# A change to a kernel

A Trainium2 kernel in raw Bass. Each change is traced through the code before it is run; then its result is given, and at the end why.

## The inputs

From the reference program:

~~~python
D_MODEL = 1024
BATCH = 1
SEQ = 256
DEPTH = 2
HEAD_DIM = 64
N_MIXERS = 4
GROUP_WIDTH = D_MODEL // N_MIXERS
N_HEADS = GROUP_WIDTH // HEAD_DIM
ROPE_THETA = 10000.0
EPS = 1e-6
Q_BLOCK = 128
NEG_INF = -1e30
NSA_CMP_LEN = 32
NSA_CMP_STRIDE = 16
NSA_SLC_LEN = 64
NSA_TOP_N = 16
NSA_WINDOW = 512
NSA_FORCED_LOCAL = 2
DIFF_HALF = HEAD_DIM // 2
MLSTM_CHUNK = 64
MLSTM_CONV = 4
DILATED_PATTERNS = ((128, 1), (512, 4), (2048, 16))
DILATED_PAD = 2048
D_FF = ((8 * D_MODEL + 3 * 256 - 1) // (3 * 256)) * 256
IN_SPLITS = (
    GROUP_WIDTH,
    HEAD_DIM, HEAD_DIM,
    HEAD_DIM, HEAD_DIM,
    HEAD_DIM, HEAD_DIM,
    3 * N_HEADS,
    GROUP_WIDTH, GROUP_WIDTH, GROUP_WIDTH,
    GROUP_WIDTH, GROUP_WIDTH,
    N_HEADS, N_HEADS, GROUP_WIDTH,
    GROUP_WIDTH, GROUP_WIDTH, GROUP_WIDTH,
)
D_IN = sum(IN_SPLITS)
DEPTH_2 = 4
N_MIXERS_2 = 3
N_RET = len(range(0, DEPTH_2, N_MIXERS_2))
N_CF = len(range(1, DEPTH_2, N_MIXERS_2))
RET_HEADS = 4
RET_CHUNK = 128
def setup_inputs(seed=0):
    out = dict(first_inputs(seed))
    for name, value in second_inputs(seed + 1).items():
        if name != "x":
            out[name + "_2"] = value
    return out
def setup_inputs(seed=0):
    import zlib
    import numpy as np
    out = dict(_drawn_inputs(seed))
    spreads = {}
    factors = {'mlstm_norm': 2.957,
     'cf_b_pw1_2': 6.452,
     'cf_b_dw_2': 3.1,
     'cf_ln_b_2': 7.535,
     'cf_b_pw2_2': 4.303}
    for name, (base, spread) in spreads.items():
        noise = np.random.default_rng([zlib.crc32(name.encode()), seed]).standard_normal(out[name].shape)
        drawn = base * np.exp(spread * noise) if base else spread * noise
        out[name] = jnp.asarray(drawn.astype(out[name].dtype))
    for name, factor in factors.items():
        out[name] = (out[name] * factor).astype(out[name].dtype)
    return out
~~~

## The kernel

This version passes the check below. Parts that the changes do not touch are left out, as marked.

~~~python
import math
from contextlib import ExitStack
import numpy as np
import concourse.bass as bass
from concourse import mybir
from concourse.alu_op_type import AluOpType as ALU
F32 = mybir.dt.float32
FR = mybir.dt.float32r
I32 = mybir.dt.int32
ACT = mybir.ActivationFunctionType
AX = mybir.AxisListType
P = 128
S = 256
DM = 1024
DIN = 2964
FF1 = 2816
FF2 = 4096
EPS = 1e-6
LN_EPS = 1e-5
NEG = -1e30
# ... lines 21 to 27 stand in the diff
C_BQ, C_BK, C_BV, C_CU, C_CV, C_CI, C_CO = 652, 908, 1164, 1420, 1676, 1932, 1940
C_DQ, C_DK, C_DV = 2196, 2452, 2708
T_AQ, T_KC, T_VC, T_KS, T_KW, T_AR, T_BQ, T_BK, T_DQ, T_DK, T_MQ, T_MK = 0, 2, 3, 4, 5, 6, 8, 10, 12, 14, 12, 14
V_L = 314
V_NM, V_NF, V_CW, V_CB, V_PK, V_PV, V_WQ, V_WK = 0, 8, 16, 24, 26, 42, 58, 186
V_NG = 2 * V_L
V_GN = V_NG + 64
V_B1 = V_GN + 32
V_DW = V_B1 + 16
V_BD = V_DW + 248
V_LG = V_BD + 8
V_LB = V_LG + 8
# ... lines 40 to 63 left out
    def put(at, a):
        a = np.asarray(a, np.float32).reshape(2, P, -1)
        k[:, at:at + 2 * a.shape[2]] = a.transpose(1, 0, 2).reshape(P, -1)
# ... lines 67 to 97 left out
class Queue:
    def __init__(self, sem):
        self.sem, self.count, self.ops = sem, 0, []
    def __call__(self, fn, *after, inc=True):
        if inc:
            self.count += 1
        self.ops.append((fn, after, self.sem if inc else None, 1))
        return (self.sem, self.count)
    def dma(self, fn, sem, value, *after):
        self.ops.append((fn, after, sem, 16))
        return (sem, value)
    def issue(self, eng):
        seen = {}
        for fn, after, sem, n in self.ops:
# ... lines 112 to 120 left out
            if sem is not None:
# ... lines 122 to 125 left out
    def get(self):
        return self.idle.pop(0)
    def put(self, i, *tokens):
        self.idle.append((i, tokens))
def build(nc, A):
    ctx = ExitStack()
    with ctx:
        def sb(name, shape, dt=F32, c=ctx):
            return c.enter_context(nc.sbuf_tensor(name, shape, dt))
        sem = lambda name: ctx.enter_context(nc.semaphore(name))
        s_pe, s_act, s_dve, s_pool = sem("s_pe"), sem("s_act"), sem("s_dve"), sem("s_pool")
# ... lines 137 to 140 left out
        PE, SA, DV, PO, SP = Queue(s_pe), Queue(s_act), Queue(s_dve), Queue(s_pool), Queue(None)
# ... lines 142 to 144 left out
        X = sb("X", [P, 2, DM])
        AH = sb("AH", [P, 8, S], FR)
        AL = sb("AL", [P, 8, S], FR)
        VT = sb("VT", [P, 8, S])
        XS = sb("XS", [P, 2, DM])
        VEC = sb("VEC", [P, NV])
# ... lines 151 to 158 stand in the diff
        G = AR[:, 0:2 * DM].rearrange("p (a n) -> p a n", a=2)
        st_at = [0]
# ... lines 161 to 167 stand in the diff
        rD, rW, rH = Ring(3), Ring(2), Ring(2)
        ID = KC[:, K_ID:K_ID + P]
# ... lines 170 to 180 left out
        def bc(ap, axis, n):
            a = ap.unsqueeze(axis)
            shape = list(a.shape)
            shape[axis] = n
            return a.to_broadcast(shape)
        t_x = SP.dma(lambda e: e.dma_start(X[:, :, :], A["x"].rearrange("(t p) d -> p t d", p=P)), s_x, 16)
        t_vec = SP.dma(lambda e: e.dma_start(VEC[:, :], A["vec"]), s_vec, 16)
        t_const = SP.dma(lambda e: e.dma_start(KC[:, :], A["const"][:, 0:K_DM]), s_const, 16)
        t_row = SP.dma(lambda e: e.dma_start(ROW[:, :], A["row"][0:1, 0:2 * R_L].to_broadcast([P, 2 * R_L])), s_row, 16)
        t_ones = PO(lambda e: e.memset(ONES[:, :], 1.0))
        t_mh = PO(lambda e: e.memset(MH[:, :], -0.5))
# ... lines 192 to 212 left out
        for i in range(4):
# ... lines 214 to 226 left out
            else:
                for col in (1024, 2048, 0, 1536, 2560, 512):
                    matrix(A["sc_w_in"][0], col, 512, DM)
                for nb in range(2):
                    matrix(A["sc_w_out"][0], nb * 512, 512, DM)
            for b in range(9):
# ... lines 233 to 238 stand in the diff
        hl_free = {}
        ready = {}
        state = {"load": 0, "conv": 0, "use": 0}
# ... lines 242 to 259 left out
        def convert_next():
            c = state["conv"]
            if c >= len(chunks):
                return
            state["conv"] += 1
            src, kt, n = chunks[c]
            if isinstance(src, list):
                hl_free[c] = hl_free.get(c - NHL, ())
                return
            r, h, m = raw[c % NRAW], c % NHL, kt * n
            loaded = loaded_at[c]
            free = hl_free.get(c - NHL, ())
            th = SA(lambda e: e.activation(wh[h][:, 0:m], r[:, 0:m], ACT.Copy), loaded, *free)
            tl = DV(lambda e: e.tensor_tensor(wl[h][:, 0:m], r[:, 0:m], wh[h][:, 0:m].bitcast(F32), ALU.subtract), loaded, th, *free)
            raw_free[c] = (th, tl)
            ready[c] = (th, tl)
            while state["load"] < len(chunks) and state["load"] - NRAW in raw_free:
                load_next()
        for _ in range(NRAW):
            load_next()
        for _ in range(2):
            convert_next()
        def use():
            if isinstance(chunks[state["use"]][0], list):
                state["use"] += 1
                convert_next()
            c = state["use"]
            state["use"] += 1
            _, kt, n = chunks[c]
            view = lambda t: t[c % NHL][:, 0:kt * n].rearrange("p (k n) -> p k n", k=kt)
            return c, kt, n, view(wh), view(wl), ready[c]
        def rows_times(acth, actl, nk, after, seed=None):
            for out in rows_steps(acth, actl, nk, after, seed):
                pass
            return out
        def rows_steps(acth, actl, nk, after, seed=None):
            slot, free = rD.get()
            ps = psD[slot]
            k0 = 0
            if seed is not None:
# ... lines 300 to 322 stand in the diff
                c, kt, n, H_, L_, got = use()
                for k in range(kt):
                    kk = k0 + k
                    for f in range(n // P):
                        o = ps[:, f // 2, (f % 2) * S:(f % 2) * S + S]
                        h, lo = H_[:, k, f * P:(f + 1) * P], L_[:, k, f * P:(f + 1) * P]
                        a, b = acth[:, kk, :], actl[:, kk, :]
                        first = kk == 0 and f % 2 == 0
                        w = tuple(got) + tuple(free) + tuple(after(kk))
                        PE(lambda e, o=o, w_=h, m=a, s_=first: e.matmul(o, w_, m, start=s_, stop=False, skip_group_check=True), *w, inc=False)
                        PE(lambda e, o=o, w_=h, m=b: e.matmul(o, w_, m, start=False, stop=False, skip_group_check=True), inc=False)
                        last = k == kt - 1 and f == n // P - 1
                        tok = PE(lambda e, o=o, w_=lo, m=a, z=kk == nk - 1: e.matmul(o, w_, m, start=False, stop=z, skip_group_check=True), inc=last)
# ... lines 336 to 342 stand in the diff
            w = tuple(got) + tuple(after)
            for k in range(kt):
# ... lines 345 to 352 left out
        def open_rows():
            (a, fa), (b, fb) = rD.get(), rD.get()
# ... lines 355 to 360 stand in the diff
            rH.put(x, tok)
        def get_wide():
            if rD.idle:
# ... lines 364 to 376 left out
        def split(hi, lo, src, *after):
            th = SA(lambda e: e.activation(hi, src, ACT.Copy), *after)
            tl = DV(lambda e: e.tensor_tensor(lo, src, hi.bitcast(F32), ALU.subtract), th, *after)
            return th, tl
        def rstd_of(ss, n, scale, eps, *after):
            ms, r = stat(n), stat(n)
            t = DV(lambda e: e.tensor_scalar(ms, ss, scale, eps, ALU.mult, ALU.add), *after)
            return r, PO(lambda e: e.tensor_tensor(r, ms, MH[:, 0:n], ALU.pow), t, t_mh)
# ... lines 385 to 400 left out
        vt_free = [[(), ()], [(), ()]]
        xs_free = [(), ()]
        def vt_wait():
            return tuple(x for y in vt_free for z in y for x in z)
        def vt_set(*tokens):
            for t in range(2):
# ... lines 407 to 451 stand in the diff
        prev_pe = ()
        def first_layer(l, xr, prev_pe):
# ... lines 454 to 456 left out
            Z = asb([P, 2, DIN])
            FT = asb([P, 16, S])
            CU = asb([P, 2, S + 4])
# ... lines 460 to 462 left out
            GBT = asb([P, H, S])
            BLK = [GBT[:, 2 * i:2 * i + 2, :].rearrange("p a (b n) -> p (a b) n", b=8) for i in range(2)]
            KB = Z[:, 0, C_CU:C_CU + S].rearrange("p (j n) -> p j n", j=2)
# ... lines 466 to 472 stand in the diff
            DNL = asb([P, 64])
            LM = UC[:, 0, 0:64]
            TM = UC[:, 0, :]
# ... lines 476 to 482 left out
            vt_in = vt_wait()
# ... lines 484 to 486 left out
            o_done = [[], []]
            k = {}
            def z_stream():
# ... lines 490 to 496 stand in the diff
                    rD.put(slot, ta, td)
                    k["z", col] = (ta, td)
                act_free[0] = (tok,)
# ... lines 500 to 523 left out
            def rope(a, dim, cc, sn, ns, *after):
                nh = a.shape[2]
                hf = dim // 2
                tmp = VF[:, 0:2 * nh * dim].rearrange("p (t h d) -> p t h d", t=2, h=nh)
# ... lines 528 to 534 stand in the diff
                k["rope"] = t_
                return t_
            def heads(col, nh, dim):
# ... lines 538 to 583 left out
            def softmax(t, q, kx, scale, bias, count, after):
# ... lines 585 to 600 left out
                if count is not None:
                    c_ = bc(KC[:, count + t * S:count + t * S + n], 1, H)
                    t4 = DV(lambda e: e.tensor_tensor(e_, e_, c_, ALU.mult), t3)
# ... lines 604 to 609 left out
            def values(col):
                return lambda kt, h: Z[:, kt, col + (h // 2) * P:col + (h // 2) * P + P]
# ... lines 612 to 619 stand in the diff
            lv = ROW[:, rb + R_LAM:rb + R_LAM + 128].rearrange("p (a c d) -> p a c d", a=2, c=2)
# ... lines 621 to 625 left out
            t_lam = DV(lambda e: e.scalar_tensor_tensor(lam, le[:, 0:1], lam_init, le[:, 1:2], ALU.add, ALU.subtract), t1)
# ... lines 627 to 656 left out
            def gates_prep():
# ... lines 658 to 677 left out
                t_f = DV(lambda e: e.tensor_copy(sg[:, 4], psW[w][:, 0:8].rearrange("p (t g) -> p t g", t=2)), tok)
                rW.put(w, t_f)
# ... lines 680 to 689 stand in the diff
                    tok = (tok,)
# ... lines 691 to 787 left out
                            t_c = DV(lambda e, w=w, q=q: e.tensor_copy(CS[0:32, 0, q * 64:(q + 1) * 64], psW[w][0:32, 0:64]), tok, k["qk"])
# ... lines 789 to 841 left out
                    k["oa", t] = DV(lambda e, t=t, a3=a3, cf=cf: e.tensor_tensor(osl(t, 0), a3, bc(cf, 2, 64), ALU.mult), tok, t1, *ofree)
                    rW.put(w, k["oa", t])
            def shared_keys(t, gi, ktile, vcol):
# ... lines 845 to 847 left out
                tz = DV(lambda e: e.tensor_tensor(in_order(cf), in_order(rz), by_pair(gate[:, t, 4 * gi + 4:4 * gi + 8]), ALU.mult), tz, k["gate"])
                yield from until(("oa", t), "qk")
                w, av, tok, rds = yield from weighted(t, e_, te, lambda kt, h: Z[:, kt, vcol:vcol + P])
# ... lines 851 to 860 stand in the diff
                for c in range(2):
                    sub = lambda tile: (lambda h: FT[(h % 2) * 64 + c * 32:(h % 2) * 64 + c * 32 + 32, tile + h // 2, :])
                    x, e_, te, rz, tz = yield from softmax(t, sub(T_BQ), sub(T_BK), 32.0 ** -0.5, K_CB, None, (k["b"],))
                    if c == 1:
                        tz = DV(lambda e, rz=rz: e.tensor_scalar(rz, rz, lam, None, ALU.mult), tz, t_lam)
                    w, av, tok, rds = yield from weighted(t, e_, te, values(C_BV))
                    rE.put(x, *rds)
# ... lines 868 to 877 stand in the diff
            def dilated(t):
                yield from until("d")
                x, e_, te, rz, tz = yield from softmax(t, lambda h: half(T_DQ, h), lambda h: half(T_DK, h), 0.125, K_DB, K_DC, (k["d"],))
# ... lines 881 to 891 left out
            together(z_stream(), tasks, WIDTH)
# ... lines 893 to 902 stand in the diff
            blocks, g_ready = [], {}
            first_free = vt_wait()
            nblk = -(-FF1 // 512)
# ... lines 906 to 917 stand in the diff
                    blocks.append(hidden(g4, nf, t1))
                    g_ready[b] = blocks[b][2]
                    act_free[0] = (tok,)
                if b:
# ... lines 922 to 933 stand in the diff
        for l in range(2):
            xr, prev_pe = first_layer(l, xr, prev_pe)
        gcount = [0, 0]
        def gains(G, i, src, *after):
            gcount[i] += 1
            return SP.dma(lambda e: e.dma_start(G[:, i, :], src.to_broadcast([P, DM])), s_g[i], 16 * gcount[i], *after)
# ... lines 940 to 971 stand in the diff
            kind, j = i % 3, i // 3
            def load_gains(*after):
                return gains(G, 0, A["norm_g"][i, 1:2, :], *g_free[0], *after), gains(G, 1, A["norm_g"][i, 3:4, :], *g_free[1], *after)
# ... lines 975 to 978 left out
            if kind == 0:
# ... lines 980 to 997 left out
                for dst, turn in ((SI, 0.0), (CO, 0.25)):
# ... lines 999 to 1007 left out
                    t1 = SA(lambda e, dst=dst: e.activation(dst[:, :], rr, ACT.Sin), t1)
                t_cs = t1
# ... lines 1010 to 1016 stand in the diff
                    t2 = DV(lambda e, p4=p4, b4=b4, SI=SI: e.tensor_tensor(b4, p4, bc(SI[:, :], 1, 4), ALU.mult), tok)
                    put_wide(slot, t2)
                    D = (QT if nb < 2 else KT)[:, (nb % 2) * 4:(nb % 2) * 4 + 4, :]
# ... lines 1020 to 1023 left out
                for h in range(H):
                    for s_ in range(2):
# ... lines 1026 to 1030 left out
                        m = slice(0, 256) if s_ == 0 else slice(256, 384)
                        t_pt = DV(lambda e, w=w, h=h, n=n, m=m, PT=PT, DMK=DMK: e.tensor_tensor(PT[:, h, m], psW[w][:, 0:n], DMK[:, h, m], ALU.mult), tok, t_dm)
# ... lines 1033 to 1039 stand in the diff
                t_v = (ta, t_v)
                acc, accfree = open_rows()
# ... lines 1042 to 1048 stand in the diff
                    for t in range(2):
                        w, free = rW.get()
# ... lines 1051 to 1064 left out
                def transposed_head(h):
# ... lines 1066 to 1068 left out
                    for t in range(2):
# ... lines 1070 to 1074 left out
                        tv.append(DV(lambda e, w=w, t=t, g=g: e.tensor_tensor(v4[:, :, t * P:(t + 1) * P], psW[w].rearrange("p (i n) -> p i n", i=4), g, ALU.mult), tp, *wait))
# ... lines 1076 to 1089 left out
            elif kind == 1:
                msb([P, 2, DM])
                HP = msb([P, 8, S + 30])
                HC = msb([P, 8, S])
# ... lines 1094 to 1146 stand in the diff
                    seeds[0] += 1
                    for t in range(2):
                        PE(lambda e, t=t, nb=nb: e.matmul(ps[:, t, :], ONES[0:1, :], B2[:, nb * 512:(nb + 1) * 512], start=True, stop=False), t_b2, *free, inc=False)
            else:
                msb([P, 2, DM])
                U = msb([P, 8, S + 2])
                CV = msb([P, 8, S])
                t_z = PO(lambda e, U=U: e.memset(U[:, :, 0:2], 0.0), *base)
                cr = {}
# ... lines 1156 to 1162 stand in the diff
                    ta = SA(lambda e, v4=v4, p4=p4: e.activation(v4, p4, ACT.Copy), tok, *vfree)
                    put_wide(slot, ta)
# ... lines 1165 to 1179 left out
                for b in range(2):
                    v4, t1 = cr[b]
# ... lines 1182 to 1188 stand in the diff
                for nb in range(2):
                    slot, ps, tok, _ = rows_times(xh, xl, nk, m_after, seed)
# ... lines 1191 to 1194 left out
            act_ready = norm_to_act(xr, V_NG + 16 * i + 8)
            acc, accfree = open_rows()
# ... lines 1197 to 1203 stand in the diff
                    t1 = SA(lambda e, r4=r4, p4=p4: e.activation(r4, p4, ACT.Relu), tok, *(first_free if b < 2 else blocks[b - 2][2]))
                    put_wide(slot, t1)
# ... lines 1206 to 1222 left out
        SP.ops.append((lambda e: e.wait_ge(s_out, 32), (), None, 0))
# ... lines 1224 to 1282 left out
~~~

## The check

Each version is built for the chip and then run in the instruction-level simulator with its race detector on. The run must end, and the outputs must be finite and agree with the reference within bounds. A version can fail by a data race, a semaphore race, a deadlock, NaN or inf, wrong values, a read of memory that it has not written, or a refusal by the build. The simulator fills memory that was never written with NaN and refuses most reads of bytes that still belong to an earlier tile.

## Change 1, to the kernel above

~~~diff
--- before.py
+++ after.py
@@ -21,7 +21,7 @@
 H = 4
 NRAW = 4
 NHL = 3
-WIDTH = 4
+WIDTH = 6
 CH = 2048
 ZB = ((1420, 512), (1932, 264), (0, 512), (512, 396), (908, 512), (2196, 512), (2708, 256))
 C_AQ, C_KC, C_VC, C_KS, C_VS, C_KW, C_VW, C_AG = 0, 256, 320, 384, 448, 512, 576, 640
@@ -151,8 +151,9 @@
         KC = sb("KC", [P, K_DM])
         ROW = sb("ROW", [P, 2 * R_L])
         ONES = sb("ONES", [P, P])
-        MH = sb("MH", [P, S])
-        ST = sb("ST", [P, 896])
+        MH = sb("MH", [P, 8])
+        DG = sb("DG", [P, 2, P])
+        ST = sb("ST", [P, 888])
         HH = [sb(f"HH{i}", [P, 4, S], FR) for i in range(2)]
         HL = [sb(f"HL{i}", [P, 4, S], FR) for i in range(2)]
         AR = sb("AR", [P, 16384])
@@ -161,7 +162,7 @@
         def stat(n):
             a = st_at[0]
             st_at[0] += n
-            assert st_at[0] <= 896
+            assert st_at[0] <= 888
             return ST[:, a:a + n]
         psD = [ctx.enter_context(nc.psum_tensor(f"psD{i}", [P, 2, 512], F32)) for i in range(4)]
         psW = [psD[3][:, i, :] for i in range(2)]
@@ -233,6 +234,7 @@
                 if b < 8:
                     matrix(A["mlp_w1"][i], b * 512, 512, DM)
                 rows(A["mlp_w2"][i], (b - 1) * 512, 512)
+        by_t = {}
         raw_free = {}
         raw_count = [0] * NRAW
         loaded_at = {}
@@ -300,23 +302,30 @@
                 seed(ps, free)
             while k0 < nk:
                 c, kt, n, H_, L_, got = use()
-                for k in range(kt):
-                    kk = k0 + k
-                    for t in range(2):
+                toks = []
+                for t in range(2):
+                    for k in range(kt):
+                        kk = k0 + k
                         o = ps[:, t, 0:n]
                         a = acth[:, kk, t * P:(t + 1) * P]
                         b = actl[:, kk, t * P:(t + 1) * P]
                         first = kk == 0 and seed is None
-                        w = tuple(got) + tuple(free) + tuple(after(kk))
+                        w = tuple(got) + tuple(free) + tuple(after(kk, t))
                         PE(lambda e, o=o, a=a, m=H_[:, k, :], f=first: e.matmul(o, a, m, start=f, stop=False), *w, inc=False)
                         PE(lambda e, o=o, a=a, m=L_[:, k, :]: e.matmul(o, a, m, start=False, stop=False), inc=False)
                         last = k == kt - 1
                         tok = PE(lambda e, o=o, a=b, m=H_[:, k, :], z=kk == nk - 1: e.matmul(o, a, m, start=False, stop=z), inc=last)
+                    toks.append(tok)
+                by_t[slot] = toks
                 hl_free[c] = (tok,)
                 k0 += kt
                 convert_next()
                 yield slot, ps, tok, n
         def cols_times(acth, actl, nk, after):
+            for out in cols_steps(acth, actl, nk, after):
+                pass
+            return out
+        def cols_steps(acth, actl, nk, after):
             slot, ps, free = get_wide()
             k0 = 0
             while k0 < nk:
@@ -336,7 +345,7 @@
                 hl_free[c] = (tok,)
                 k0 += kt
                 convert_next()
-            return slot, ps, tok, n // P
+                yield slot, ps, tok, n // P
         def rows_part(ps, hh, hl, kt, first, last, *after):
             c, kt_, n, H_, L_, got = use()
             assert kt_ == kt
@@ -355,6 +364,24 @@
             return [(a, psD[a]), (b, psD[b])], (fa, fb)
         def add_rows(acc, free, blk, first, last):
             x, kt, got = blk
+            if last:
+                two = [use(), use()]
+                for t in range(2):
+                    for nb in range(2):
+                        c, _, n, H_, L_, ready_ = two[nb]
+                        ps = acc[nb][1]
+                        for k in range(kt):
+                            o, a, b = ps[:, t, 0:n], HH[x][:, k, t * P:(t + 1) * P], HL[x][:, k, t * P:(t + 1) * P]
+                            PE(lambda e, o=o, a=a, m=H_[:, k, :]: e.matmul(o, a, m, start=False, stop=False), *ready_, *got, inc=False)
+                            PE(lambda e, o=o, a=a, m=L_[:, k, :]: e.matmul(o, a, m, start=False, stop=False), inc=False)
+                            tok = PE(lambda e, o=o, a=b, m=H_[:, k, :], z=k == kt - 1: e.matmul(o, a, m, start=False, stop=z), inc=k == kt - 1)
+                        by_t[acc[nb][0]] = (by_t[acc[nb][0]][0], tok) if t else (tok,)
+                        hl_free[c] = (tok,)
+                        acc[nb] = acc[nb][:2] + (tok,)
+                convert_next()
+                convert_next()
+                rH.put(x, tok)
+                return
             for nb in range(2):
                 tok = rows_part(acc[nb][1], HH[x], HL[x], kt, first, last, *got, *free[nb])
                 acc[nb] = acc[nb][:2] + (tok,)
@@ -407,45 +434,58 @@
                 for j in range(2):
                     vt_free[t][j] = tokens
         act_free = [()]
-        def transposed(src, t, gain, after, reads):
-            out = []
+        def of(ready_):
+            return lambda kk, t=None: [x for u in ((0, 1) if t is None else (t,)) for x in ready_[u][kk // 4]]
+        def transposed(src, t, gain, after, scale=None):
+            tv, vs, reads = [], [], []
             for j in range(2):
                 w, free = rW.get()
                 for i in range(4):
-                    tp = PE(lambda e, w=w, i=i, j=j: e.transpose(psW[w][:, i * P:(i + 1) * P], src[:, t, (4 * j + i) * P:(4 * j + i + 1) * P], ID),
-                            *after, *free, t_const, inc=i == 3)
+                    a = src[:, t, (4 * j + i) * P:(4 * j + i + 1) * P]
+                    if scale is None:
+                        tp = PE(lambda e, w=w, i=i, a=a: e.transpose(psW[w][:, i * P:(i + 1) * P], a, ID), *after, *free, t_const, inc=i == 3)
+                    else:
+                        tp = PE(lambda e, w=w, i=i, a=a: e.matmul(psW[w][:, i * P:(i + 1) * P], a, scale, start=True, stop=True), *after, *free, inc=i == 3)
                 v = VT[:, 4 * j:4 * j + 4, t * P:(t + 1) * P]
                 p3 = psW[w].rearrange("p (i n) -> p i n", i=4)
                 if gain is None:
-                    tv = DV(lambda e, v=v, p3=p3: e.tensor_copy(v, p3), tp, *vt_free[t][j])
+                    tv.append(DV(lambda e, v=v, p3=p3: e.tensor_copy(v, p3), tp, *vt_free[t][j]))
                 else:
                     g = bc(VEC[:, gain + 4 * j:gain + 4 * j + 4], 2, P)
-                    tv = DV(lambda e, v=v, p3=p3, g=g: e.tensor_tensor(v, p3, g, ALU.mult), tp, t_vec, *vt_free[t][j])
-                rW.put(w, tv)
-                th, tl = split(AH[:, 4 * j:4 * j + 4, t * P:(t + 1) * P], AL[:, 4 * j:4 * j + 4, t * P:(t + 1) * P], v, tv, *act_free[0])
-                vt_free[t][j] = (th, tl)
-                out += [th, tl]
+                    tv.append(DV(lambda e, v=v, p3=p3, g=g: e.tensor_tensor(v, p3, g, ALU.mult), tp, t_vec, *vt_free[t][j]))
+                rW.put(w, tv[j])
+                vs.append(v)
                 reads.append(tp)
-            return out
+            for j in range(2):
+                vt_free[t][j] = split(AH[:, 4 * j:4 * j + 4, t * P:(t + 1) * P], AL[:, 4 * j:4 * j + 4, t * P:(t + 1) * P], vs[j], tv[j], *act_free[0])
+            return list(vt_free[t]), tuple(reads)
+        def rstd_of_halves(ss, t0, t1):
+            part, ms, r = stat(1), stat(1), stat(1)
+            t0 = DV(lambda e: e.tensor_scalar(part, ss[:, 0:1], 1.0 / DM, EPS, ALU.mult, ALU.add), t0)
+            t1 = DV(lambda e: e.scalar_tensor_tensor(ms, ss[:, 1:2], 1.0 / DM, part, ALU.mult, ALU.add), t1, t0)
+            return r, PO(lambda e: e.tensor_tensor(r, ms, MH[:, 0:1], ALU.pow), t1, t_mh)
+        dg_free = [(), ()]
         def norm_to_act(x_ready, gain):
             ready_ = []
             for t in range(2):
-                ss = stat(1)
-                ta = SA(lambda e, t=t, ss=ss: e.activation(XS[:, t, :], X[:, t, :], ACT.Square, accum_out=ss), *x_ready[t], *xs_free[t])
-                r, tr = rstd_of(ss, 1, 1.0 / DM, EPS, ta)
-                ts = DV(lambda e, t=t, r=r: e.tensor_scalar(XS[:, t, :], X[:, t, :], r, None, ALU.mult), tr, ta, *x_ready[t])
-                reads = []
-                ready_ += transposed(XS, t, gain, [ts], reads)
-                xs_free[t] = tuple(reads)
+                ss, ts = stat(2), []
+                for nb in range(2):
+                    cut = slice(nb * 512, (nb + 1) * 512)
+                    ts.append(SA(lambda e, t=t, cut=cut, ss=ss, nb=nb: e.activation(XS[:, t, cut], X[:, t, cut], ACT.Square, accum_out=ss[:, nb:nb + 1]), x_ready[t][nb], *xs_free[t]))
+                xs_free[t] = tuple(ts)
+                r, tr = rstd_of_halves(ss, *ts)
+                td = DV(lambda e, t=t, r=r: e.tensor_scalar(DG[:, t, :], ID, r, None, ALU.mult), tr, t_const, *dg_free[t])
+                got, dg_free[t] = transposed(X, t, gain, (td, *x_ready[t]), DG[:, t, :])
+                ready_.append(got)
             return ready_
-        xr = [(t_x,), (t_x,)]
+        xr = [(t_x, t_x), (t_x, t_x)]
         def residual(nb_list, nk, acth, actl, after):
             toks = [[], []]
             for nb in range(2):
                 slot, ps, tok, n = rows_times(acth, actl, nk, after)
                 for t in range(2):
                     xs = X[:, t, nb * 512:(nb + 1) * 512]
-                    tx = DV(lambda e, xs=xs, ps=ps, t=t: e.tensor_tensor(xs, ps[:, t, :], xs, ALU.add), tok, *xr[t])
+                    tx = DV(lambda e, xs=xs, ps=ps, t=t: e.tensor_tensor(xs, ps[:, t, :], xs, ALU.add), by_t[slot][t], xr[t][nb])
                     toks[t].append(tx)
                 rD.put(slot, tx)
             return [tuple(toks[0]), tuple(toks[1])], tok
@@ -466,7 +506,7 @@
             VB = Z[:, 1, C_CU:C_CU + S]
             VF = VT[:, :, :].rearrange("p a b -> p (a b)")
             KR = VF[:, 1536:2048].rearrange("p (i t n) -> p i t n", i=2, t=2)
-            DG = VF[:, 1024:1536].rearrange("p (h n) -> p h n", h=H)
+            DQ = VF[:, 1024:1536].rearrange("p (h n) -> p h n", h=H)
             CS = UC[:, 1, :].rearrange("p (t n) -> p t n", t=2)
             PC = CU[:, 0, 0:P]
             SG = asb([P, 64])
@@ -490,7 +530,7 @@
                 for col, n in ZB:
                     while not rD.idle:
                         yield
-                    for slot, ps, tok, n in rows_steps(AH, AL, 8, lambda kk: act_ready):
+                    for slot, ps, tok, n in rows_steps(AH, AL, 8, of(act_ready)):
                         yield
                     ta = SA(lambda e, ps=ps, col=col, n=n: e.activation(Z[:, 0, col:col + n], ps[:, 0, 0:n], ACT.Copy), tok)
                     td = DV(lambda e, ps=ps, col=col, n=n: e.tensor_copy(Z[:, 1, col:col + n], ps[:, 1, 0:n]), tok)
@@ -528,7 +568,7 @@
                 c_ = bc(KC[:, cc:cc + 2 * dim].rearrange("p (t d) -> p t d", t=2), 2, nh)
                 s_ = bc(KC[:, sn:sn + dim].rearrange("p (t d) -> p t d", t=2), 2, nh)
                 n_ = bc(KC[:, ns:ns + dim].rearrange("p (t d) -> p t d", t=2), 2, nh)
-                DV(lambda e: e.tensor_tensor(tmp[:, :, :, 0:hf], a[:, :, :, hf:dim], n_, ALU.mult), *after, *vt_in, t_const)
+                DV(lambda e: e.tensor_tensor(tmp[:, :, :, 0:hf], a[:, :, :, hf:dim], n_, ALU.mult), *after, *vt_in, t_const, *([k["rope"]] if "rope" in k else []))
                 t_ = DV(lambda e: e.tensor_tensor(tmp[:, :, :, hf:dim], a[:, :, :, 0:hf], s_, ALU.mult))
                 t_ = DV(lambda e: e.tensor_tensor(a, a, c_, ALU.mult), t_)
                 t_ = DV(lambda e: e.tensor_tensor(a, a, tmp, ALU.add), t_)
@@ -612,8 +652,8 @@
             def head_norm(t, g, after):
                 o3 = osl(t, g)
                 ss = stat(4)
-                t_ = DV(lambda e: e.tensor_tensor(tm3, o3, o3, ALU.mult), after, k["qk"])
-                t_ = DV(lambda e: e.tensor_reduce(ss, tm3, AX.X, ALU.add), t_)
+                t_ = DV(lambda e: e.tensor_tensor(tm3, o3, o3, ALU.mult), after, k["qk"], k.get("tm", k["qk"]))
+                k["tm"] = t_ = DV(lambda e: e.tensor_reduce(ss, tm3, AX.X, ALU.add), t_)
                 r, t_ = rstd_of(ss, 4, 1.0 / 64, EPS, t_)
                 yield
                 return o3, DV(lambda e: e.tensor_tensor(o3, o3, bc(r, 2, 64), ALU.mult), t_)
@@ -680,10 +720,10 @@
                 t_gg = DV(lambda e: e.tensor_tensor(sg[:, 5], Z[:, :, C_CI:C_CI + 4], sg[:, 4], ALU.subtract), t_f)
                 tok = ()
                 for s_ in range(2):
-                    t1 = DV(lambda e, s_=s_: e.tensor_tensor(DG.rearrange("p (i j) n -> p i j n", i=2), bc(bc(ID, 1, 2), 1, 2), bc(by_pair(sg[:, 5, s_, :]), 3, P), ALU.mult), t_gg, *vt_in, t_const, *tok)
+                    t1 = DV(lambda e, s_=s_: e.tensor_tensor(DQ.rearrange("p (i j) n -> p i j n", i=2), bc(bc(ID, 1, 2), 1, 2), bc(by_pair(sg[:, 5, s_, :]), 3, P), ALU.mult), t_gg, *vt_in, t_const, *tok)
                     yield
                     w2, free = yield from slot_of(rW)
-                    tok = PE(lambda e, w2=w2: e.matmul(psW[w2], ONES[:, :], DG, start=True, stop=True), t1, *free)
+                    tok = PE(lambda e, w2=w2: e.matmul(psW[w2], ONES[:, :], DQ, start=True, stop=True), t1, *free)
                     t_gb = SA(lambda e, w2=w2, s_=s_: e.activation(GBT[:, :, s_ * P:(s_ + 1) * P], psW[w2].rearrange("p (h n) -> p h n", h=H), ACT.Copy), tok)
                     rW.put(w2, t_gb)
                     vt_out.append(tok)
@@ -851,10 +891,10 @@
                 rE.put(x, *rds)
                 yield
                 pv = av[:, :, 0:64] if gi == 0 else av[:, :, 64:128]
-                t1 = DV(lambda e: e.tensor_tensor(tm3, pv, bc(cf, 2, 64), ALU.mult), tok, tz, k["qk"])
+                t1 = DV(lambda e: e.tensor_tensor(tm3, pv, bc(cf, 2, 64), ALU.mult), tok, tz, k["qk"], k.get("tm", k["qk"]))
                 rW.put(w, t1)
                 t1 = DV(lambda e: e.tensor_tensor(opair(t), opair(t), tm3.rearrange("p (i j) d -> p i j d", i=2), ALU.add), t1, k["oa", t])
-                k["oa", t] = t1
+                k["oa", t] = k["tm"] = t1
                 o_done[t].append(t1)
             def differential(t):
                 yield from until("b", "qk")
@@ -868,10 +908,10 @@
                     yield
                     for pv, hs, pl in parts(av):
                         dst = osl(t, 1, hs) if c == 0 else tm3[:, hs, :]
-                        t1 = DV(lambda e, dst=dst, pv=pv, pl=pl, rz=rz: e.tensor_tensor(dst, pv, bc(rz[:, pl], 2, 64), ALU.mult), tok, tz, *ofree, k["qk"])
+                        t1 = DV(lambda e, dst=dst, pv=pv, pl=pl, rz=rz: e.tensor_tensor(dst, pv, bc(rz[:, pl], 2, 64), ALU.mult), tok, tz, *ofree, k["qk"], k.get("tm", k["qk"]))
                     rW.put(w, t1)
                 o3 = osl(t, 1)
-                t1 = DV(lambda e: e.tensor_tensor(o3, o3, tm3, ALU.subtract), t1)
+                k["tm"] = t1 = DV(lambda e: e.tensor_tensor(o3, o3, tm3, ALU.subtract), t1)
                 o3, t1 = yield from head_norm(t, 1, t1)
                 t1 = DV(lambda e: e.tensor_tensor(o3, o3, bc(DNL[:, :], 1, H), ALU.mult), t1, t_dn)
                 o_done[t].append(t1)
@@ -893,10 +933,9 @@
             vt_set(k["rope"], *vt_out)
             act_ready = []
             for t in range(2):
-                reads = []
-                act_ready += transposed(O, t, None, o_done[t], reads)
-                xs_free[t] = tuple(reads)
-            xr, tok = residual(None, 8, AH, AL, lambda kk: act_ready)
+                got, xs_free[t] = transposed(O, t, None, o_done[t])
+                act_ready.append(got)
+            xr, tok = residual(None, 8, AH, AL, of(act_ready))
             act_free[0] = (tok,)
             act_ready = norm_to_act(xr, vb + V_NF)
             acc, accfree = open_rows()
@@ -906,12 +945,12 @@
             for b in range(nblk + 1):
                 if b < nblk:
                     nf = min(4, FF1 // P - 4 * b)
-                    slot, ps, tok, _ = cols_times(AH, AL, 8, lambda kk: act_ready)
+                    slot, ps, tok, _ = cols_times(AH, AL, 8, of(act_ready))
                     g4 = VT[:, 4 * (b % 2):4 * (b % 2) + nf, :]
                     p4 = ps[:, :, :].rearrange("p a (b n) -> p (a b) n", b=2)[:, 0:nf, :]
                     t1 = SA(lambda e, g4=g4, p4=p4: e.activation(g4, p4, ACT.Silu), tok, *(first_free if b < 2 else g_ready[b - 2]))
                     put_wide(slot, t1)
-                    slot, ps, tok, _ = cols_times(AH, AL, 8, lambda kk: act_ready)
+                    slot, ps, tok, _ = cols_times(AH, AL, 8, of(act_ready))
                     p4 = ps[:, :, :].rearrange("p a (b n) -> p (a b) n", b=2)[:, 0:nf, :]
                     t1 = DV(lambda e, g4=g4, p4=p4: e.tensor_tensor(g4, p4, g4, ALU.mult), tok, t1)
                     put_wide(slot, t1)
@@ -922,12 +961,13 @@
                     add_rows(acc, accfree, blocks[b - 1], b == 1, b == nblk)
             vt_set(*g_ready[nblk - 2], *g_ready[nblk - 1])
             out = [[], []]
-            for nb, (slot, ps, tok) in enumerate(acc):
-                for t in range(2):
+            for t in range(2):
+                for nb, (slot, ps, tok) in enumerate(acc):
                     xs = X[:, t, nb * 512:(nb + 1) * 512]
-                    tx = DV(lambda e, xs=xs, ps=ps, t=t: e.tensor_tensor(xs, ps[:, t, :], xs, ALU.add), tok, *xr[t])
+                    tx = DV(lambda e, xs=xs, ps=ps, t=t: e.tensor_tensor(xs, ps[:, t, :], xs, ALU.add), by_t[slot][t], xr[t][nb])
                     out[t].append(tx)
-                rD.put(slot, tx)
+                    if t:
+                        rD.put(slot, tx)
             xr = [tuple(out[0]), tuple(out[1])]
             prev_pe = (tok,)
             return xr, prev_pe
@@ -940,32 +980,42 @@
         def post_norm(slots, G, i, t_g, xr):
             out = []
             for t in range(2):
-                ss = stat(2)
-                for nb, (slot, ps, tok) in enumerate(slots):
-                    ta = SA(lambda e, t=t, nb=nb, ps=ps, ss=ss: e.activation(XS[:, t, nb * 512:(nb + 1) * 512], ps[:, t, :], ACT.Square, accum_out=ss[:, nb:nb + 1]), tok, *xs_free[t])
-                s1 = stat(1)
-                t1 = DV(lambda e, ss=ss, s1=s1: e.tensor_tensor(s1, ss[:, 0:1], ss[:, 1:2], ALU.add), ta)
-                r, tr = rstd_of(s1, 1, 1.0 / DM, EPS, t1)
+                ss, ts, ty = stat(2), [], []
+                for nb, (slot, ps, _) in enumerate(slots):
+                    junk = VT[:, 4 * nb:4 * nb + 4, t * P:(t + 1) * P]
+                    p3 = ps[:, t, :].rearrange("p (i n) -> p i n", i=4)
+                    y = XS[:, t, nb * 512:(nb + 1) * 512]
+                    g = G[:, i, nb * 512:(nb + 1) * 512]
+                    tok = by_t[slot][t]
+                    ts.append(SA(lambda e, nb=nb, ss=ss, junk=junk, p3=p3: e.activation(junk, p3, ACT.Square, accum_out=ss[:, nb:nb + 1]), tok, *vt_free[t][nb]))
+                    ty.append(DV(lambda e, y=y, ps=ps, t=t, g=g: e.tensor_tensor(y, ps[:, t, :], g, ALU.mult), tok, t_g, *xs_free[t]))
+                    vt_free[t][nb] = (ts[nb],)
+                    if t == 1:
+                        rD.put(slot, *ts, *ty)
+                r, tr = rstd_of_halves(ss, *ts)
                 toks = []
-                for nb, (slot, ps, tok) in enumerate(slots):
+                for nb in range(2):
                     y = XS[:, t, nb * 512:(nb + 1) * 512]
                     xx = X[:, t, nb * 512:(nb + 1) * 512]
-                    t2 = DV(lambda e, y=y, ps=ps, t=t, r=r, nb=nb: e.scalar_tensor_tensor(y, ps[:, t, :], r, G[:, i, nb * 512:(nb + 1) * 512], ALU.mult, ALU.mult), tr, ta, t_g)
-                    if t == 1:
-                        rD.put(slot, t2)
-                    toks.append(DV(lambda e, y=y, xx=xx: e.tensor_tensor(xx, xx, y, ALU.add), t2, *xr[t]))
+                    toks.append(DV(lambda e, y=y, xx=xx, r=r: e.scalar_tensor_tensor(xx, y, r, xx, ALU.mult, ALU.add), tr, ty[nb], xr[t][nb]))
                 xs_free[t] = tuple(toks)
                 out.append(tuple(toks))
+            t2 = ty[1]
             return out, t2
         g_free = [prev_pe, prev_pe]
         t_g = gains(G, 0, A["norm_final"].rearrange("(a n) -> a n", a=1), *g_free[0])
         for t in range(2):
-            ss = stat(1)
-            ta = SA(lambda e, t=t, ss=ss: e.activation(XS[:, t, :], X[:, t, :], ACT.Square, accum_out=ss), *xr[t], *xs_free[t])
-            r, tr = rstd_of(ss, 1, 1.0 / DM, EPS, ta)
-            t1 = DV(lambda e, t=t, r=r: e.scalar_tensor_tensor(X[:, t, :], X[:, t, :], r, G[:, 0, :], ALU.mult, ALU.mult), tr, ta, t_g, *xr[t])
-            xr[t] = (t1,)
-            xs_free[t] = (ta,)
+            ss, ts, toks = stat(2), [], []
+            for nb in range(2):
+                cut = slice(nb * 512, (nb + 1) * 512)
+                ts.append(SA(lambda e, t=t, ss=ss, cut=cut, nb=nb: e.activation(XS[:, t, cut], X[:, t, cut], ACT.Square, accum_out=ss[:, nb:nb + 1]), xr[t][nb], *xs_free[t]))
+            r, tr = rstd_of_halves(ss, *ts)
+            for nb in range(2):
+                cut = slice(nb * 512, (nb + 1) * 512)
+                t1 = DV(lambda e, t=t, r=r, cut=cut: e.scalar_tensor_tensor(X[:, t, cut], X[:, t, cut], r, G[:, 0, cut], ALU.mult, ALU.mult), tr, t_g, ts[nb], xr[t][nb])
+                toks.append(t1)
+            xr[t] = tuple(toks)
+            xs_free[t] = tuple(ts)
         g_free[0] = (t1,)
         base = prev_pe
         def second_layer(i, xr, base):
@@ -1010,7 +1060,7 @@
                 vt_set(t1)
                 tb = (t_cs,)
                 for nb in range(4):
-                    slot, ps, tok, _ = cols_times(AH, AL, 8, lambda kk: act_ready)
+                    slot, ps, tok, _ = cols_times(AH, AL, 8, of(act_ready))
                     p4 = ps[:, :, :].rearrange("p a (b n) -> p (a b) n", b=2)
                     a4, b4 = VT[:, 0:4, :], VT[:, 4:8, :]
                     t1 = DV(lambda e, p4=p4, a4=a4, CO=CO: e.tensor_tensor(a4, p4, bc(CO[:, :], 1, 4), ALU.mult), tok, *tb)
@@ -1033,7 +1083,7 @@
                         rW.put(w, t_pt)
                 t_g0, t_g1 = load_gains(tok)
                 for nb in range(4):
-                    slot, ps, tok, _ = rows_times(AH, AL, 8, lambda kk: act_ready)
+                    slot, ps, tok, _ = rows_times(AH, AL, 8, of(act_ready))
                     ta = SA(lambda e, ps=ps, nb=nb, V=V: e.activation(V[:, 0, nb * 512:(nb + 1) * 512], ps[:, 0, :], ACT.Copy), tok)
                     t_v = DV(lambda e, ps=ps, nb=nb, V=V: e.tensor_copy(V[:, 1, nb * 512:(nb + 1) * 512], ps[:, 1, :]), tok)
                     rD.put(slot, ta, t_v)
@@ -1042,7 +1092,7 @@
                 y_tok, blocks, ga_free = {}, {}, [(), ()]
                 def gated(h):
                     ga = GA[h % 2]
-                    slot, ps, tok, _ = rows_times(AH, AL, 8, lambda kk: act_ready)
+                    slot, ps, tok, _ = rows_times(AH, AL, 8, of(act_ready))
                     t_ga = SA(lambda e: e.activation(ga, ps[:, :, :], ACT.Silu), tok, *ga_free[h % 2], *base)
                     rD.put(slot, t_ga)
                     act_free[0] = (tok,)
@@ -1094,53 +1144,102 @@
                 MN = msb([P, S])
                 SQ = msb([P, 8, S])
                 B2 = msb([P, DM])[0:1, :]
+                DW = [msb([P, 16, P]) for _ in range(3)]
                 t_z = PO(lambda e, HP=HP: e.memset(HP[:, :, 0:30], 0.0), *base)
                 t_b2 = SP.dma(lambda e, B2=B2: e.dma_start(B2[:, :], A["row"][0:1, R_B2:R_B2 + DM]), s_row, 32, *base)
-                tc = ()
-                conv = []
+                conv = {}
                 vfree = vt_wait()
+                jobs = [(f, k0, min(31, k0 + 16)) for f in (4, 5, 6) for k0 in (0, 16)]
+                dw_ready, dw_used = {}, {}
+                def diagonals(n):
+                    f, k0, k1 = jobs[n]
+                    m = k1 - k0
+                    dst, wv = DW[n % 3][:, 0:m, :], VEC[:, V_DW + 31 * f + k0:V_DW + 31 * f + k1]
+                    dw_ready[n] = PO(lambda e: e.tensor_tensor(dst, bc(ID, 1, m), bc(wv, 2, P), ALU.mult), *base, t_vec, t_const, *([dw_used[n - 3]] if n > 2 else []))
+                for n in range(3):
+                    diagonals(n)
+                def taps(tiles, th):
+                    tk = {}
+                    for k in range(31):
+                        for f in tiles:
+                            w = VEC[:, V_DW + 31 * f + k:V_DW + 31 * f + k + 1]
+                            o, x = HC[:, f, :], HP[:, f, k:S + k]
+                            if k == 0:
+                                b = VEC[:, V_BD + f:V_BD + f + 1]
+                                tk[f] = DV(lambda e, o=o, x=x, w=w, b=b: e.tensor_scalar(o, x, w, b, ALU.mult, ALU.add), th, t_z, *base)
+                            else:
+                                tk[f] = DV(lambda e, o=o, x=x, w=w: e.scalar_tensor_tensor(o, x, w, o, ALU.mult, ALU.add), tk[f])
+                            conv[f] = tk[f]
+                            yield
+                def some(steps, n):
+                    for _ in zip(range(n), steps):
+                        pass
+                early = iter(())
                 for b in range(2):
-                    slot, ps, tok, _ = cols_times(AH, AL, 8, lambda kk: act_ready)
+                    for slot, ps, tok, _ in cols_steps(AH, AL, 8, of(act_ready)):
+                        some(early, 20)
                     p4 = ps[:, :, :].rearrange("p a (b n) -> p (a b) n", b=2)
                     for f in range(4):
                         col = V_B1 + 8 + 4 * b + f
                         ta = SA(lambda e, b=b, f=f, col=col, p4=p4: e.activation(VT[:, 4 * b + f, :], p4[:, f, :], ACT.Sigmoid, bias=VEC[:, col:col + 1]), tok, *vfree)
                     put_wide(slot, ta)
-                    slot, ps, tok, _ = cols_times(AH, AL, 8, lambda kk: act_ready)
+                    for slot, ps, tok, _ in cols_steps(AH, AL, 8, of(act_ready)):
+                        some(early, 20)
                     q4 = ps[:, :, :].rearrange("p a (b n) -> p (a b) n", b=2)
                     for f in range(4):
                         col = V_B1 + 4 * b + f
                         th = DV(lambda e, b=b, f=f, col=col, q4=q4, HP=HP: e.scalar_tensor_tensor(HP[:, 4 * b + f, 30:S + 30], q4[:, f, :], VEC[:, col:col + 1], VT[:, 4 * b + f, :], ALU.add, ALU.mult), tok, ta, *base)
                     put_wide(slot, th)
-                    vt_set(th)
-                    for f in range(4 * b, 4 * b + 4):
-                        wv = VEC[:, V_DW + 31 * f:V_DW + 31 * f + 31]
-                        t1 = DV(lambda e, f=f, wv=wv, HP=HP, HC=HC: e.tensor_scalar(HC[:, f, :], HP[:, f, 0:S], wv[:, 0:1], VEC[:, V_BD + f:V_BD + f + 1], ALU.mult, ALU.add), th, t_z, *base)
-                        for k in range(1, 31):
-                            t1 = DV(lambda e, f=f, k=k, wv=wv, HP=HP, HC=HC: e.scalar_tensor_tensor(HC[:, f, :], HP[:, f, k:S + k], wv[:, k:k + 1], HC[:, f, :], ALU.mult, ALU.add), t1)
-                        conv.append(t1)
+                    if b == 0:
+                        early = taps((0, 1, 2, 3), th)
+                vt_set(th)
                 act_free[0] = (tok,)
+                for _ in early:
+                    pass
+                for n, (f, k0, k1) in enumerate(jobs):
+                    if k0 == 0:
+                        w, free = rW.get()
+                    for k in range(k0, k1):
+                        tok = PE(lambda e, w=w, k=k, f=f, d=DW[n % 3][:, k - k0, :]: e.matmul(psW[w][:, 0:S], d, HP[:, f, k:S + k], start=k == 0, stop=k == 30),
+                                 dw_ready[n], th, t_z, *free, inc=k == k1 - 1)
+                    dw_used[n] = tok
+                    if n + 3 < len(jobs):
+                        diagonals(n + 3)
+                    if k1 == 31:
+                        conv[f] = SA(lambda e, w=w, f=f: e.activation(HC[:, f, :], psW[w][:, 0:S], ACT.Identity, bias=VEC[:, V_BD + f:V_BD + f + 1]), tok, *base)
+                        rW.put(w, conv[f])
+                for _ in taps((7,), th):
+                    pass
+                order = (0, 1, 2, 3, 7, 4, 5, 6)
                 w, free = rW.get()
-                for f in range(8):
-                    tok = PE(lambda e, w=w, f=f, HC=HC: e.matmul(psW[w][:, 0:S], ONES[:, :], HC[:, f, :], start=f == 0, stop=f == 7), conv[f], t_ones, *free, inc=f == 7)
-                t1 = DV(lambda e, w=w, MN=MN: e.tensor_scalar(MN[:, :], psW[w][:, 0:S], 1.0 / DM, None, ALU.mult), tok)
+                for f in order:
+                    tok = PE(lambda e, w=w, f=f, HC=HC: e.matmul(psW[w][:, 0:S], ONES[:, :], HC[:, f, :], start=f == 0, stop=f == 6), conv[f], t_ones, *free, inc=f == 6)
+                t1 = DV(lambda e, w=w, MN=MN: e.tensor_scalar(MN[:, :], psW[w][:, 0:S], 1.0 / DM, None, ALU.mult), tok, *base)
                 rW.put(w, t1)
-                t1 = DV(lambda e, MN=MN, HC=HC: e.tensor_tensor(HC[:, :, :], HC[:, :, :], bc(MN[:, :], 1, 8), ALU.subtract), t1)
-                t2 = SA(lambda e, SQ=SQ, HC=HC: e.activation(SQ[:, :, :], HC[:, :, :], ACT.Square), t1)
                 w, free = rW.get()
-                for f in range(8):
-                    tok = PE(lambda e, w=w, f=f, SQ=SQ: e.matmul(psW[w][:, 0:S], ONES[:, :], SQ[:, f, :], start=f == 0, stop=f == 7), t2, *free, inc=f == 7)
-                t2 = DV(lambda e, w=w, MN=MN: e.tensor_scalar(MN[:, :], psW[w][:, 0:S], 1.0 / DM, LN_EPS, ALU.mult, ALU.add), tok, t1)
+                centred = []
+                for j in range(2):
+                    h4, q4 = HC[:, 4 * j:4 * j + 4, :], SQ[:, 4 * j:4 * j + 4, :]
+                    tc = DV(lambda e, h4=h4: e.tensor_tensor(h4, h4, bc(MN[:, :], 1, 4), ALU.subtract), t1)
+                    t2 = SA(lambda e, h4=h4, q4=q4: e.activation(q4, h4, ACT.Square), tc, *base)
+                    centred.append(tc)
+                    for f in range(4 * j, 4 * j + 4):
+                        tok = PE(lambda e, w=w, f=f, SQ=SQ: e.matmul(psW[w][:, 0:S], ONES[:, :], SQ[:, f, :], start=f == 0, stop=f == 7), t2, *free, inc=f == 7)
+                t2 = DV(lambda e, w=w, MN=MN: e.tensor_scalar(MN[:, :], psW[w][:, 0:S], 1.0 / DM, LN_EPS, ALU.mult, ALU.add), tok, *centred)
                 rW.put(w, t2)
-                t2 = PO(lambda e, MN=MN: e.tensor_tensor(MN[:, :], MN[:, :], MH[:, :], ALU.pow), t2)
-                t2 = DV(lambda e, MN=MN, HC=HC: e.tensor_tensor(HC[:, :, :], HC[:, :, :], bc(MN[:, :], 1, 8), ALU.mult), t2)
+                t2 = SA(lambda e, MN=MN: e.activation(MN[:, :], MN[:, :], ACT.Sqrt), t2)
+                t2 = DV(lambda e, MN=MN: e.reciprocal(MN[:, :], MN[:, :]), t2)
+                scaled = []
+                for j in range(2):
+                    h4 = HC[:, 4 * j:4 * j + 4, :]
+                    scaled.append(DV(lambda e, h4=h4: e.tensor_tensor(h4, h4, bc(MN[:, :], 1, 4), ALU.mult), t2, centred[j]))
                 cr = {}
                 for f in range(8):
-                    t3 = SA(lambda e, f=f, SQ=SQ, HC=HC: e.activation(SQ[:, f, :], HC[:, f, :], ACT.Silu, bias=VEC[:, V_LB + f:V_LB + f + 1], scale=VEC[:, V_LG + f:V_LG + f + 1]), t2, tok)
+                    t3 = SA(lambda e, f=f, SQ=SQ, HC=HC: e.activation(SQ[:, f, :], HC[:, f, :], ACT.Silu, bias=VEC[:, V_LB + f:V_LB + f + 1], scale=VEC[:, V_LG + f:V_LG + f + 1]), scaled[f // 4], tok)
                     if f % 4 == 3:
                         cr[f // 4] = split(AH[:, f - 3:f + 1, :], AL[:, f - 3:f + 1, :], SQ[:, f - 3:f + 1, :], t3, *act_free[0])
                 xh, xl, nk = AH, AL, 8
-                m_after = lambda kk, cr=cr: cr[kk // 4]
+                m_after = lambda kk, t=None, cr=cr: cr[kk // 4]
                 seeds = [0]
                 def seed(ps, free, B2=B2, t_b2=t_b2, seeds=seeds):
                     nb = seeds[0]
@@ -1156,7 +1255,7 @@
                 vfree = vt_wait()
                 for b in range(2):
                     def four(b=b):
-                        slot, ps, tok, _ = cols_times(AH, AL, 8, lambda kk: act_ready)
+                        slot, ps, tok, _ = cols_times(AH, AL, 8, of(act_ready))
                         return slot, ps[:, :, :].rearrange("p a (b n) -> p (a b) n", b=2), tok
                     v4 = VT[:, 4 * b:4 * b + 4, :]
                     slot, p4, tok = four()
@@ -1182,7 +1281,7 @@
                     cr[b] = split(AH[:, 4 * b:4 * b + 4, :], AL[:, 4 * b:4 * b + 4, :], v4, t1, tok)
                 vt_set(*cr[0], *cr[1])
                 xh, xl, nk = AH, AL, 8
-                m_after = lambda kk, cr=cr: cr[kk // 4]
+                m_after = lambda kk, t=None, cr=cr: cr[kk // 4]
                 seed = None
             if kind:
                 slots = []
@@ -1197,7 +1296,7 @@
             blocks, first_free = [], vt_wait()
             for b in range(9):
                 if b < 8:
-                    slot, ps, tok, _ = cols_times(AH, AL, 8, lambda kk: act_ready)
+                    slot, ps, tok, _ = cols_times(AH, AL, 8, of(act_ready))
                     act_free[0] = (tok,)
                     r4 = VT[:, 4 * (b % 2):4 * (b % 2) + 4, :]
                     p4 = ps[:, :, :].rearrange("p a (b n) -> p (a b) n", b=2)
~~~

### Trace

1. Hunks in order.
- `WIDTH` 4→6: first-layer tasks in flight.
- `MH` [P,256]→[P,8], new `DG` [P,2,128], `ST` 896→888 with its assert.
- `by_t` dictionary. `rows_steps` has t outside k and one token per t. `cols_steps` becomes a generator.
- `add_rows` has a last-block branch using two weight chunks.
- `transposed` can multiply by a diagonal. `rstd_of_halves`, `norm_to_act`, `xr` per half, `residual`.
- First layer: `DG`→`DQ`, extra `k["rope"]` and `k["tm"]` waits, `of(act_ready)`, final adds t-outer.
- `post_norm` and the `norm_final` block work by halves.
- Conformer: diagonals in `DW`, PE taps for tiles 4–6, DVE taps for the others, Sqrt and reciprocal.
- `m_after` takes t.

2. Space, in bytes per partition. `MH` loses 248·4 = 992, `ST` loses 32, and `DG` adds 256·4 = 1024. The net is 0, so the fixed SBUF total is unchanged. Conformer arena in elements: 2048 + 8·286 = 2288 + 2048 + 256 + 2048 + 1024 + 3·2048 = 15856, against `AR` at 16384. It fits.

3. Does `stat` overrun 888? Each `norm_to_act` goes from 3 to 5 columns per t. That is 4 norms in the first stack and 8 in the second, +48, plus +4 for `norm_final`. `post_norm` stays at 2+3 = 5. The growth is 52 columns; the hidden users prevent a total, so this remains a small risk. Printed `MH[:, 0:n]` uses have n of 1 or 4, within 8.

4. `rows_steps`, two chunks of kt=4. Chunk 0: t=0, k=0..3, then t=1. Start is set at kk=0 for each t, and `ps[:, t, 0:n]` is a separate 2 KiB bank per t, so neither start clears the other's bits. Chunk 1 accumulates and stops at kk=7. The increment at k=3 of each t gives two tokens. `by_t[slot][0]` from chunk 1 covers all of t=0, because the Trainium skill's TensorE page says matmuls complete in program order. `hl_free[c]` holds the t=1 token, the later of the two. Sound.

5. Can two `use()` calls outrun conversion? Two chunks are converted at the start and each use is followed by one conversion, so conv = use+2. Chunks c and c+1 both have `ready`. Both `hl_free` values are set before the two `convert_next()` calls, which write slots (c+2)%3 and c%3; the latter waits on `hl_free[c]`. `rows_part` opened the accumulators at the first block, so start=False is right. `by_t[acc[nb][0]]` becomes (tok,), then (old, tok): two entries. The retention call is not printed; if it goes through `add_rows` with last true, the key exists. Nothing visible decides it.

6. Diagonal scaling: `matmul(psW.., a, scale)` gives sum_p X[p,m]·DG[p,n] = X[n,m]·r[n], the scaled transpose. Operands are fp32 SBUF and output is fp32 PSUM, 128 columns. Each of four start=True matmuls completes its own region, so clearing bits harms nothing. `DG` is rewritten only after `dg_free[t]`, the PE tokens of both j. `X` is now read by PE; its next writer waits on `by_t[slot][t]` or a later token of that queue. WAR is closed.

7. `of(act_ready)` indexes `ready_[u][kk // 4]`: u 0..1, j 0..1, each a (th, tl) pair. Columns pass no t and obtain both. `list(vt_free[t])` copies, so a later `vt_set` cannot alter it. Every printed `xr[t]` has two entries: t_x twice, residual, final adds, `norm_final`, `post_norm`.

8. `norm_to_act` squares write halves of `XS` and wait on `xs_free[t]`, then record themselves. `O` is filled later from projections that depend on AH, which depends on r and both squares. Ordered transitively.

9. With six tasks, can `tm3` mix between tasks? In `differential`, the c==1 writes and the subtract have no yield between them. `head_norm` has none between multiply and reduce, and `shared_keys` none between product and add. Each first write waits on `k.get("tm", ...)`. `rope` waits on its predecessor. The rings' release order in `together` and `weighted` is left out, so a circular wait cannot be shown.

10. `post_norm`: junk squares go to VT with `vt_free[t][nb]`. PE's `by_t` token also follows the splits that read VT. `y` goes to XS with `xs_free[t]`, then `scalar_tensor_tensor(xx, y, r, xx...)` gives (ps·g)·r + x, the old value. `rD.put(slot, *ts, *ty)` at t=1 covers both engines; earlier t=0 reads precede them on their queues, and the token count covers them.

11. In the same loop, SA reads `p3` and DV reads `ps[:, t, :]`, both after `tok` alone. Formerly DV waited for `ta`. These are the same bank and quadrants, two reads, unordered. The Trainium skill's PSUM page says such reads collide on silicon, reads against reads included. No bytes change, so an ordinary data race does not exist; it is a fault only if the detector treats paired reads as a bank conflict. This stays open.

12. Conformer taps. `zip(range(20), steps)` takes exactly 20, four times in b=1, so 80 of 124; the rest are drained. k=0 waits on th and t_z, and later taps chain on `tk[f]`. They read HP tiles 0–3 while b=1 writes 4–7.

13. Diagonals: jobs 0..5, m = 16 or 15. Job 0 writes DW[0]; job 3 reuses it after `dw_used[0]`; job 5 uses DW[2] after `dw_used[2]`. GpSimd touches SBUF only. PE starts at k=0, stops at k=30, and waits on `dw_ready[n]`, th, t_z. SA evacuates with bias, matching the DVE form's added `V_BD`.

14. Mean: order (0,1,2,3,7,4,5,6) starts at 0 and stops at 6, where the increment is. Variance: f 0..7, stop at 7. `MN` is overwritten after `*centred`; Sqrt then reciprocal chain on t2. Silu overwrites SQ after tok, the PE reads. HC scaling follows the squares through PE. New arena writes carry `*base`. Sqrt-then-reciprocal equals power -0.5 within loose bounds.

15. Weighing. Arithmetic, flags, indices and buffer reuse close on printed lines. The riskiest new access is the paired ScalarE and VectorE read of one bank in step 11; no line orders it, but neither access writes those bytes, and the later bank reuse is closed by `rD.put(slot, *ts, *ty)`. Ring pressure at width 6 and the stat total are lesser unseen risks. A pass is forecast, with a bank conflict as the leading alternative.

Verdict before the run: it passes the check (chance of passing: 64 in 100).

### Result

The version failed with a data race.

~~~text
PsumBankConflict: PSUM bank conflict (core 0): DVE READ(psD2) and the earlier Activation READ(psD2) both use PSUM bank 4, partitions 0-31, and nothing orders them: the earlier instruction is Activation instruction #413 and engine DVE is only synchronized with Activation instructions through #412.
Prior Instruction I-1927 : ACT Activation wait:S[s_dve]>=771 out=[dt.float32@VT_set:[[2048, 128], [256, 4], [1, 128]], dt.float32@ST_set+630:[[888, 128], [1, 1]]] in=[dt.float32@psD2_set:[[1024, 128], [1, 512]], 0, 1, 0] func=ActivationFunctionType.Square  update:S[s_act]++1
Current Instruction I-4579 : DVE TensorTensor wait:S[s_pool]>=54 out=[dt.float32@XS_set:[[2048, 128], [1, 512]]] in=[dt.float32@psD2_set:[[1024, 128], [1, 512]], dt.float32@AR_set:[[16384, 128], [1, 512]]] op=AluOpType.mult  update:S[s_dve]++1
~~~

## Trying a fix

Step 11 named this pair but left it open. Activation #413 is the Square reading `p3`, the DVE multiply reads `ps[:, t, :]`, both in psD2's bank 4; DVE is synchronized only through #412. The multiply must wait for `ts[nb]`, restoring the order `ta` once gave.

~~~diff
--- before.py
+++ after.py
@@ -989,5 +989,5 @@
                     tok = by_t[slot][t]
                     ts.append(SA(lambda e, nb=nb, ss=ss, junk=junk, p3=p3: e.activation(junk, p3, ACT.Square, accum_out=ss[:, nb:nb + 1]), tok, *vt_free[t][nb]))
-                    ty.append(DV(lambda e, y=y, ps=ps, t=t, g=g: e.tensor_tensor(y, ps[:, t, :], g, ALU.mult), tok, t_g, *xs_free[t]))
+                    ty.append(DV(lambda e, y=y, ps=ps, t=t, g=g: e.tensor_tensor(y, ps[:, t, :], g, ALU.mult), tok, ts[nb], t_g, *xs_free[t]))
                     vt_free[t][nb] = (ts[nb],)
                     if t == 1:
~~~

Each multiply now starts after the Square of its own bank, for both t and both nb. The Square waits only for `tok` and `vt_free`, never for this multiply, so no cycle arises, and no memory is added. The printed z_stream copies read different banks and need no change. The conformer, which likely runs after the reported conflict, may hide another fault; its printed waits look complete. Chance of passing: 85 in 100.

The patched version passed the check.

The run confirms the missing order between the paired reads, and shows no second fault in this check; the patched version was not run on a chip. The patch cures the fault. It gives up the overlap of Square and multiply on one bank, while reads of the two slots may still overlap. "The multiply must wait for `ts[nb]`" is too strong: a Square waiting for the multiply would order them too.

## Why change 1 failed

The deciding rule is the check's: two engines' accesses to one PSUM bank and quadrant need an order, reads included. Before the change, `post_norm`'s VectorE read waited on `tr, ta`, with `ta` the later Square.

A chip could be harmed too, if the two reads overlap in time: the PSUM page measured ScalarE read against VectorE read as raising `PSUM_COLLISION` and mostly returning wrong data.

The trace in hindsight. Step 11 reached the exact pair, noted "Formerly DV waited for `ta`", and cited the page saying that reads collide with reads. It then set this aside with "No bytes change, so an ordinary data race does not exist" and left it open. Its "it is a fault only if the detector treats paired reads as a bank conflict" is false for a chip, where such reads can collide without any detector. Step 15 kept it as the leading alternative to a pass.

The unchecked assumption was that only changed bytes count. The check reports a PSUM bank conflict as a data race, and the page's rule is per bank × quadrant, reads included.

The recounts hold: 15856 elements in the conformer arena, 52 more stat columns, and 80 of 124 taps.

To carry over. When a change drops or moves a wait between two engines that access PSUM, check that their accesses to the same bank and quadrant are still ordered, reads against reads included. A shared wait on the matmul token orders neither reader against the other.
